# A change to a kernel

A Trainium2 kernel in raw Bass. Each change is traced through the code before it is run; then its result is given, and at the end why.

## The inputs

From the reference program:

~~~python
D_MODEL = 2048
BATCH = 1
SEQ = 256
DEPTH = 2
HEAD_DIM = 128
ROPE_THETA = 10000.0
NORM_EPS = 1e-6
A_HEADS = 8
A_WIDTH = A_HEADS * HEAD_DIM
DIL_CONFIGS = ((128, 1), (512, 4), (2048, 16))
B_HEADS = 4
B_VDIM = 2 * HEAD_DIM
B_WIDTH = B_HEADS * B_VDIM
Q_BLOCK = 128
C_HEADS = D_MODEL // HEAD_DIM
C_WIDTH = C_HEADS * HEAD_DIM
MOBA_BLOCK = 256
MOBA_TOPK = 3
MOBA_Q_CHUNK = 16
AB_IN = 3 * A_WIDTH + 3 * B_WIDTH + (A_WIDTH + B_WIDTH)
C_IN = 4 * C_WIDTH
N_AB = (DEPTH + 1) // 2
N_C = DEPTH // 2
DEPTH_2 = 1
GRID_W = 64
CTX_LEN = 256
EPS = 1e-6
D_SGU = D_MODEL // 4
SGU_HEADS = 4
SGU_HD = D_SGU // SGU_HEADS
SGU_CHUNK = 128
D_MLSTM = D_MODEL // 2
MLSTM_HEADS = 4
MLSTM_HD = D_MLSTM // MLSTM_HEADS
MLSTM_CHUNK = 128
QK_CONV = 3
D_POOL = D_MODEL // 4
POOL_WINDOWS = (2, 4, 8, 16)
POOL_GC = D_POOL // len(POOL_WINDOWS)
N_GATES = 2 * 2 * MLSTM_HEADS
OFF_U = 0
OFF_V = OFF_U + D_SGU
OFF_P = OFF_V + D_SGU
OFF_Q = OFF_P + D_POOL
OFF_O = OFF_Q + D_MLSTM
def setup_inputs(seed=0):
    out = dict(first_inputs(seed))
    for name, value in second_inputs(seed + 1).items():
        if name != "x":
            out[name + "_2"] = value
    return out
def setup_inputs(seed=0):
    import zlib
    import numpy as np
    out = dict(_drawn_inputs(seed))
    spreads = {}
    factors = {'norm_ab': 3.896,
     'subln_ab': 7.206,
     'norm_c': 8.0,
     'final_norm': 2.671,
     'ctx_2': 4.337,
     'c_ctx_2': 4.682,
     'ada_b_2': 2.958,
     'norm_mix_2': 4.111,
     'norm_ffn_2': 19.4,
     'sgu_norm_2': 8.0,
     'sgu_b_2': 4.645,
     'mlstm_norm_2': 41.325,
     'pool_scale_2': 3.379,
     'qk_conv_2': 3.021}
    for name, (base, spread) in spreads.items():
        noise = np.random.default_rng([zlib.crc32(name.encode()), seed]).standard_normal(out[name].shape)
        drawn = base * np.exp(spread * noise) if base else spread * noise
        out[name] = __import__('jax').numpy.asarray(drawn.astype(out[name].dtype))
    for name, factor in factors.items():
        out[name] = (out[name] * factor).astype(out[name].dtype)
    return out
~~~

## The kernel

This version passes the check below. Parts that the changes do not touch are left out, as marked.

~~~python
import math
from contextlib import ExitStack
import numpy as np
import concourse.bass as bass
from concourse import mybir
F32, F32R, BF16 = mybir.dt.float32, mybir.dt.float32r, mybir.dt.bfloat16
I32, U32 = mybir.dt.int32, mybir.dt.uint32
ALU, ACT, AX = mybir.AluOpType, mybir.ActivationFunctionType, mybir.AxisListType
P = 128
S = 256
T = S // P
D = 2048
K = D // P
HD = 128
EPS = 1e-6
NEG = -1e30
N = 512
KC = 2
Q = K // KC
RAW = 4
WS = 4
PRE = 4
GRID_W, WINDOWS = 64, (2, 4, 8, 16)
MH, MD = 4, 256
U_AT, V_AT, PL_AT, Q_AT, O_AT, K_AT, VM_AT, G_AT = 0, 512, 1024, 1536, 2560, 3584, 4608, 5632
PH, PK, NK = 8, 16, 128
DIL = ((128, 1), (512, 4), (2048, 16))
def shape_constants():
# ... lines 29 to 35 left out
    eye = np.eye(P, dtype=np.float32)
# ... lines 37 to 49 left out
def window_tables():
    rows, cols = S // GRID_W, GRID_W
# ... lines 52 to 61 left out
def kernel_body(nc, A, out):
    ctx = ExitStack()
    with ctx:
        BASE = 16512
        H_AT = BASE
        X_AT = H_AT + 65536
        XT_AT = X_AT + 16384
        RAW_AT = XT_AT + 32768
        WS_AT = RAW_AT + 32768
        C_AT = WS_AT + 32768
        cursor = [C_AT]
        def at(name, shape, offset, dt=F32):
            return nc.alloc_sbuf_tensor_at(name, shape, dt, offset=offset)
        def const(name, shape, dt=F32):
# ... lines 76 to 80 left out
        def sem(name):
            return ctx.enter_context(nc.semaphore(name))
        h = at("h", [P, T, 4 * D], H_AT)
        h_r = at("h_r", [P, T, 4 * D], H_AT, F32R)
        x = at("x", [P, T, D], X_AT)
        xt_hi = at("xt_hi", [P, K, S], XT_AT, F32R)
        xt_lo = at("xt_lo", [P, K, S], XT_AT + 16384, F32R)
        raw = at("raw", [P, RAW, KC, N], RAW_AT)
        w_hi = at("w_hi", [P, WS, N], WS_AT, F32R)
# ... lines 90 to 96 stand in the diff
        g_ab = const("g_ab", [P, K])
        g_c = const("g_c", [P, K])
        first_const = cursor[0]
        rope_cos = const("rope_cos_sb", [P, T, HD])
# ... lines 101 to 109 left out
        m_col = const("m_col", [P, 12, K])
# ... lines 111 to 114 left out
        mod = const("mod", [P, 3, K])
# ... lines 116 to 118 left out
        rot_at = cursor[0]
# ... lines 120 to 151 left out
        rows = {n: at(f"row_{n}", [MH, 2, S], XT_AT + 16384 + i * 2048) for i, n in enumerate(("i", "f", "b", "m", "a_true", "nm_true", "wk", "wp"))}
# ... lines 153 to 160 left out
        conv = [at(f"conv{i}", [P, S], WS_AT + 16640 + i * 1024) for i in range(2)]
        mlstm_g = at("mlstm_g", [P, 1024], WS_AT + 18688)
        square = at("square", [P, 1024], WS_AT + 22784)
        def state(d, hh, b):
            o = 5632 + (hh * 2 + b) * (MD + 1)
            return h[:, d, o:o + MD + 1]
        sgu_w = at("sgu_w_sb", [P, 4, P], WS_AT)
        sgu_g = at("sgu_g", [P, 512], WS_AT + 2048)
        pool_w = at("pool_w_sb", [P, 4, P], WS_AT + 4096)
# ... lines 170 to 178 stand in the diff
        pq_t = [at(f"pq_t{i}", [P, T, 4, P], H_AT + 24576 + i * 4096) for i in range(2)]
        less = [at(f"less{t}", [P, 4, NK], o) for t, o in ((0, WS_AT + 16384), (1, XT_AT + 26624))]
        cand = [at(f"cand{t}", [P, PH, 256], o) for t, o in ((0, WS_AT + 18432), (1, XT_AT + 2048))]
        less2 = [at(f"less2{t}", [P, 6, 256], o) for t, o in ((0, WS_AT + 26624), (1, XT_AT + 10240))]
        match = [at(f"match{t}", [P, PH * PK, 16], o) for t, o in ((0, WS_AT), (1, XT_AT + 16384))]
        top_v = at("top_v", [P, T, 16, 16], RAW_AT + 16384)
        top_i = at("top_i", [P, T, 16, 16], RAW_AT + 18432, U32)
        top_f = at("top_f", [P, T, 16, 16], RAW_AT + 20480)
        best_v = at("best_v", [P, T, PH, PK], RAW_AT + 22528)
# ... lines 188 to 194 left out
        count16 = at("count16_sb", [P, 16], RAW_AT + 30848)
        keys = at("keys", [P, 2, NK], RAW_AT + 31744)
# ... lines 197 to 200 left out
        count128 = const("count128_sb", [P, P])
# ... lines 202 to 222 left out
        bank = ctx.enter_context(nc.psum_tensor("bank", [P, 8, 512], F32))
        x_landed = [sem(f"x_landed{i}") for i in range(4)]
        eye_landed, c_landed, const_landed, aux_landed = (sem(n) for n in ("eye_landed", "c_landed", "const_landed", "aux_landed"))
        w_landed = [sem(f"w_landed{i}") for i in range(RAW)]
        out_stored = sem("out_stored")
        stage_done = sem("stage_done")
        passed, passed_pool = sem("passed"), sem("passed_pool")
        raw_used = sem("raw_used")
        hi_ready = sem("hi_ready")
        chunk_multiplied = sem("chunk_multiplied")
        ada_landed = [sem(f"ada_landed{i}") for i in range(2)]
        ada_used = sem("ada_used")
# ... lines 235 to 241 stand in the diff
            upd_weighed upd_multiplied upd_taken ml_weighted ml_scored ml_taken ml_mixed ml_exponent ml_exped ml_scaled
            mix_ready mix_multiplied mix_scaled mix_gelu mix_square out_root out_square full_ready part_copied part_rest part_low
            back_turned hf_stored pq_copied pq_turned keys_copied keys_scored gate_shifted gate_exped chosen chosen_turned
            rings_free half_spread halves_read placed one_hot weights_taken values_free indices_copied values_high values_split values_multiplied vw_high vw_low gelued wg_ready idx_ready mix_squared mix_varied mix_rooted z_weighed y_turned y_high y_low row_summed rows_cleared bias_row_landed row_multiplied x_scaled mod_ready gates_added decays_spread coefs_taken k_turned cols_taken"""
        (silu_done, acc_summed, row_taken, gates_multiplied, ml_a, ml_row, ml_exp, conv_turned, convolved, conv_silu, conv_scaled,
         upd_weighed, upd_multiplied, upd_taken, ml_weighted, ml_scored, ml_taken, ml_mixed, ml_exponent, ml_exped, ml_scaled,
         mix_ready, mix_multiplied, mix_scaled, mix_gelu, mix_square, out_root, out_square, full_ready, part_copied, part_rest, part_low,
         back_turned, hf_stored, pq_copied, pq_turned, keys_copied, keys_scored, gate_shifted, gate_exped, chosen, chosen_turned,
         rings_free, half_spread, halves_read, placed, one_hot, weights_taken, values_free, indices_copied, values_high, values_split, values_multiplied, vw_high, vw_low, gelued, wg_ready, idx_ready, mix_squared, mix_varied, mix_rooted, z_weighed, y_turned, y_high, y_low, row_summed, rows_cleared, bias_row_landed, row_multiplied, x_scaled, mod_ready, gates_added, decays_spread, coefs_taken, k_turned, cols_taken) = (sem(n) for n in names.split())
        rows_landed = [sem(f"rows_landed{i}") for i in range(4)]
        u_landed = [sem(f"u_landed{i}") for i in range(4)]
        v_landed = [sem(f"v_landed{i}") for i in range(4)]
        block = ctx.enter_context(nc.Block())
        plan = {}
# ... lines 256 to 265 left out
        weights.update(ctx=A["w_in_2"][0], lat=A["w_in_2"][0], mix_out=A["w_out_2"][0], wq=A["peer_wq_2"][0])
# ... lines 267 to 270 left out
        def end_of_stage(eng, who):
            stages[who] += 1
            eng.drain().then_inc(stage_done, 1)
            eng.wait_ge(stage_done, 3 * stages[who])
        def wide(ap, shape):
            return ap.broadcast_to(shape)
        def stream_sp(sp, g):
            w = weights[g["name"]].rearrange("(q k p) n -> q p k n", k=KC, p=P)
            def tile(n, dt):
                for q in range(Q):
                    c = g["c0"] + Q * n + q
                    sp.wait_ge(raw_used, KC * (c + 1))
                    sp.dma_start(raw[:, q % RAW, :, :], w[q][:, :, dt(n)]).then_inc(w_landed[q % RAW], 16)
# ... lines 284 to 293 left out
        def take_h(act, g, n, s):
            act.wait_ge(chunk_multiplied, PRE + g["c0"] * KC + K * (n + 1))
            act.sem_inc(passed, 1)
            for t in range(T):
                last = act.activation(h[:, t, bass.ds(n * N + g.get("to", 0), N)], bank[:, 2 * s + t, :], ACT.Copy)
            last.then_inc(evacuated, 1)
        def gemm_act(act, g, take=False):
            def tile(n, s, before=take):
                for kk in range(K):
                    if before and kk == WS:
                        take_h(act, g, n - 1, 1 - s)
                    q = kk // KC
                    if kk % KC == 0:
                        act.wait_ge(w_landed[q % RAW], 16 * (g["c0"] // RAW + Q // RAW * n + q // RAW + 1))
                    act.wait_ge(chunk_multiplied, PRE + g["c0"] * KC + K * n + kk - WS + 1)
                    act.activation(w_hi[:, kk % WS, :], raw[:, q % RAW, kk % KC, :], ACT.Copy).then_inc(hi_ready, 1)
            tile(0, 0, False)
            pairs_then_rest(act, g["n"], tile, 1)
            if take:
                take_h(act, g, g["n"] - 1, (g["n"] - 1) % 2)
                if g["n"] % 2:
                    act.sem_inc(evacuated, 1)
        def gemm_pe(pe, g):
            def tile(n, s):
                pe.wait_ge(evacuated, PRE + g["t0"] + n - 1)
                for kk in range(K):
                    pe.wait_ge(raw_used, RAW * KC + g["c0"] * KC + K * n + kk + 1)
                    for t in range(T):
                        o = bank[:, 2 * s + t, :]
                        a_hi, a_lo = xt_hi[:, kk, t * P:(t + 1) * P], xt_lo[:, kk, t * P:(t + 1) * P]
                        b_hi, b_lo = w_hi[:, kk % WS, :], w_lo[:, kk % WS, :]
# ... lines 325 to 327 left out
                    last.then_inc(chunk_multiplied, 1)
            pairs_then_rest(pe, g["n"], tile)
        def gemm_dve(dve, g, take=None):
            def evacuate(n, s):
                dve.wait_ge(chunk_multiplied, PRE + g["c0"] * KC + K * (n + 1))
                take(dve, n, s)
            def step(n, s, before=True):
                for kk in range(K):
                    dve.wait_ge(hi_ready, PRE + g["c0"] * KC + K * n + kk + 1)
                    dve.tensor_tensor(w_lo[:, kk % WS, :], raw[:, kk // KC % RAW, kk % KC, :],
                                      w_hi[:, kk % WS, :].bitcast(F32), ALU.subtract).then_inc(raw_used, 1)
# ... lines 339 to 344 left out
        GQ = K // 4
        NG = T * GQ
        def newton(dve, r, root, v, tmp):
            dve.reciprocal(r, root)
            dve.drain()
            dve.tensor_tensor(tmp, r, r, ALU.mult)
            dve.drain()
            dve.tensor_tensor(tmp, tmp, v, ALU.mult)
            dve.drain()
            dve.tensor_scalar(tmp, tmp, -0.5, 1.5, ALU.mult, ALU.add)
            dve.drain()
            dve.tensor_tensor(r, r, tmp, ALU.mult)
        def rstd_act(act, src, u):
            act.activation(xn[:, 0, :], src[:, 0, :], ACT.Square, accum_out=small[:, 0:1]).then_inc(act_step, 1)
            act.wait_ge(norm_step, PRE + 3 * u + 1)
            act.activation(small[:, 4:4 + T], small[:, 2:2 + T], ACT.Sqrt).then_inc(act_step, 1)
        def rstd_dve(dve, u, src):
            dve.tensor_tensor_reduce(xn[:, 1, :], src[:, 1, :], src[:, 1, :], 1.0, 0.0, ALU.mult, ALU.add, small[:, 1:2])
            dve.drain()
            dve.wait_ge(act_step, PRE + 2 * u + 1)
            dve.tensor_scalar(small[:, 2:2 + T], small[:, 0:T], 1.0 / D, EPS, ALU.mult, ALU.add).then_inc(norm_step, 1)
# ... lines 366 to 436 stand in the diff
                pe.wait_ge(evacuated, PRE + plan["ab_out"]["t0"] + i // 2 + 1)
            else:
                pe.wait_ge(x_landed[i // 2], 16)
            if i >= 2:
                pe.wait_ge(lo_written, PRE + NG * v + i - 1)
            for j in range(2):
                for t in range(T):
                    last = pe.transpose(bank[:, 4 + i % 2, (j * T + t) * P:(j * T + t + 1) * P],
                                        x[:, t, (2 * i + j) * P:(2 * i + j + 1) * P], eye[:, :])
            last.then_inc(blocks_turned, 1)
        def x_high_act(act, v, i):
            act.wait_ge(blocks_turned, PRE + NG * v + i + 1)
# ... lines 449 to 451 left out
            last.then_inc(hi_written, 1)
        def x_low_dve(dve, v, i):
            dve.wait_ge(hi_written, PRE + NG * v + i + 1)
# ... lines 455 to 458 left out
            last.then_inc(lo_written, 1)
        def layer_norm_pe(pe, v, s):
# ... lines 461 to 468 left out
            if s < K and s % 2 == 0:
                pe.wait_ge(lo_written, PRE + NG * v + s // 2 + 1)
        def layer_norm_act(act, v, s):
# ... lines 472 to 478 left out
            if s == 6:
                if v:
                    act.wait_ge(evacuated, PRE + plan["ab_out"]["t0"] + 4)
# ... lines 482 to 485 left out
                act.activation(h[:, 0, 6144:6144 + D], x[:, 0, :], ACT.Square, accum_out=small[:, 0:1]).then_inc(act_step, 1)
            if s == 13:
                act.wait_ge(norm_step, PRE + 3 * v + 1)
                act.activation(small[:, 4:4 + T], small[:, 2:2 + T], ACT.Sqrt).then_inc(act_step, 1)
            if s == K + WS:
                act.wait_ge(norm_step, PRE + 3 * v + 3)
        def layer_norm_dve(dve, v, s):
# ... lines 493 to 504 left out
            if s == 10:
                dve.wait_ge(act_step, PRE + 2 * v + 1)
                dve.tensor_scalar(small[:, 2:2 + T], small[:, 0:T], 1.0 / D, EPS, ALU.mult, ALU.add).then_inc(norm_step, 1)
# ... lines 508 to 511 left out
        def split_hi_act(act, g, s):
            q = s // KC
            if s % KC == 0:
                act.wait_ge(w_landed[q % RAW], 16 * (g["c0"] // RAW + q // RAW + 1))
            act.wait_ge(chunk_multiplied, PRE + g["c0"] * KC + s - WS + 1)
            act.activation(w_hi[:, s % WS, :], raw[:, q % RAW, s % KC, :], ACT.Copy).then_inc(hi_ready, 1)
        def split_lo_dve(dve, g, s):
            dve.wait_ge(hi_ready, PRE + g["c0"] * KC + s + 1)
            dve.tensor_tensor(w_lo[:, s % WS, :], raw[:, s // KC % RAW, s % KC, :],
                              w_hi[:, s % WS, :].bitcast(F32), ALU.subtract).then_inc(raw_used, 1)
        def multiply_pe(pe, g, s, n, kk, stationary):
            pe.wait_ge(raw_used, RAW * KC + g["c0"] * KC + s + 1)
            for t in range(T):
                o = bank[:, 2 * (n % 2) + t, :]
                a_hi, a_lo = stationary(kk, t)
                b_hi, b_lo = w_hi[:, s % WS, :], w_lo[:, s % WS, :]
                pe.matmul(o, a_hi, b_hi, start=kk == 0, stop=False, skip_group_check=True)
                pe.matmul(o, a_hi, b_lo, start=False, stop=False, skip_group_check=True)
                last = pe.matmul(o, a_lo, b_hi, start=False, stop=kk == K - 1, skip_group_check=True)
            last.then_inc(chunk_multiplied, 1)
        def xt_block(kk, t):
# ... lines 533 to 568 left out
        def modulate(dve, i, v, k, to, last=True):
# ... lines 570 to 649 left out
        def take_tile_act(act, L, n):
# ... lines 651 to 653 left out
            for t in range(T):
                last = act.activation(h[:, t, at_:at_ + N], bank[:, 2 * (n % 2) + t, :], ACT.Silu if n % 4 == 0 else ACT.Copy,
                                      scale=small[:, 6 + t:7 + t])
# ... lines 657 to 998 left out
        def sum_row_pe(pe, i):
            pe.wait_ge(bias_row_landed, 16 * (i - 1))
            pe.wait_ge(row_summed, i - 1)
            for c in range(4):
                last = pe.matmul(bank[:, 4 + c, :], ones[:, :], acc[i][:, c * 512:(c + 1) * 512], start=True, stop=True)
            last.then_inc(row_multiplied, 1)
        def take_row_act(act, i):
            act.wait_ge(row_multiplied, i + 1)
            act.activation(m_row[i][:, :].rearrange("p (c n) -> p c n", c=4), bank[:, 4:8, :], ACT.Copy).then_inc(row_taken, 1)
# ... lines 1008 to 1016 left out
        def block_high_act(act, v, g, scale, shift, high):
# ... lines 1018 to 1020 left out
            for j in range(4):
                k = g % GQ * 4 + j
                act.activation(xg[:, g % 2, j * P:(j + 1) * P], bank[:, 4 + g % 4, j * P:(j + 1) * P], ACT.Identity,
                               scale=scale[:, k:k + 1], bias=shift[:, k:k + 1])
# ... lines 1025 to 1253 left out
        def ctx_gates_pe(pe, t):
            if t == 0:
                pe.wait_ge(wg_ready, 2)
            for kk in range(K):
                a_hi, a_lo = ctx_block(kk, t)
# ... lines 1259 to 1278 left out
        def ctx_conv_dve(dve, i):
            src, dst = bank[:, 4 + i % 4, 0:S], conv_c[i % 2]
# ... lines 1281 to 1337 left out
        def gates_pe(pe, u):
            for t in range(T):
                for kk in range(K):
                    a_hi, a_lo = xt_hi[:, kk, t * P:(t + 1) * P], xt_lo[:, kk, t * P:(t + 1) * P]
# ... lines 1342 to 1364 left out
        def ml_rows_dve(dve, u):
            rows, r_, chunk = row_views(u)
# ... lines 1367 to 1419 left out
        def ml_rows_act(act, u, part):
            rows, r_, _ = row_views(u)
# ... lines 1422 to 1445 left out
        def conv_dve(dve, c0, out):
            for i, (_, _, _, b) in enumerate(conv_blocks(out)):
                src, dst = bank[:, i % 4, 0:S], conv[i % 2]
# ... lines 1449 to 1603 left out
        def mixers_act(act):
# ... lines 1605 to 1611 left out
            act.activation(small[:, 4:6], small[:, 2:4], ACT.Sqrt).then_inc(mix_gelu, 1)
# ... lines 1613 to 1636 left out
        def ml_out_act(act):
# ... lines 1638 to 1641 left out
            act.activation(small[:, 24:32], small[:, 16:24], ACT.Sqrt).then_inc(out_root, 1)
# ... lines 1643 to 1663 left out
        def mixed_column(kk):
            return U_AT + kk * P if kk < 4 else Q_AT + (kk - 4) * P if kk < 12 else PL_AT + (kk - 12) * P
        def take_gated(dve, n, s):
            for t in range(T):
                o = x[:, t, bass.ds(n * N, N)]
                b = bank[:, 2 * s + t, :]
                dve.drain()
                dve.tensor_tensor(gated[:, t, :], b, m_row[0][:, bass.ds(n * N, N)], ALU.mult)
# ... lines 1672 to 1757 stand in the diff
                    last = pe.transpose(bank[:, 4 + t, j * P:(j + 1) * P], h[:, t, kk * P:(kk + 1) * P], eye[:, :])
                last.then_inc(pq_turned, 1)
        def copy_pq_act(act, n):
            for t in range(T):
                act.wait_ge(pq_turned, T * n + t + 1)
# ... lines 1763 to 1782 stand in the diff
                dve.max(best[:, 0:8], values)
                yield
            dve.drain()
# ... lines 1786 to 1798 left out
        def key_lists(dve, n, t, js, left):
            dve.wait_ge(keys_copied, T * n + t + 1)
            return top16(dve, [(scores(n, t)[:, j, :], left[:, j, :], top_v[:, t, 4 * n + j, :], top_i[:, t, 4 * n + j, :]) for j in js])
        def best_keys(dve, n, t, half):
            for _ in key_lists(dve, n, t, (2, 3) if half else (0, 1), less[0]):
                pass
# ... lines 1805 to 1875 left out
        def choose_later_dve(dve):
            yield from key_lists(dve, WQ["n"] - 1, 1, range(4), less[1])
            yield from best_pairs(dve, 1, range(4))
            yield from best_pairs(dve, 1, range(4, PH))
            yield from name_experts(dve, 1)
        def gate_exp_act(act, t):
            act.wait_ge(gate_shifted, t + 1)
# ... lines 1883 to 1888 stand in the diff
            for i in range(2):
                last = pe.transpose(b[:, (2 + i) * P:(3 + i) * P], side[:, t, i, :], eye[:, :])
            last.then_inc(chosen_turned, 1)
# ... lines 1892 to 1952 left out
        def experts_act(act):
            def take(g, t, b):
                act.wait_ge(placed, PRE + 4 * g + 4)
                act.sem_inc(passed, 1)
                act.activation(placed_w[t][:, :, bass.ds(4 * g - t * P, 4)], bank[:, 4 + b, :].rearrange("p (j c) -> p c j", j=4),
                               ACT.Copy).then_inc(weights_taken, 1)
# ... lines 1959 to 2038 left out
        def values_act(act):
            def four(m, first):
                for j in range(4):
# ... lines 2042 to 2048 left out
                    for c in range(4):
                        act.wait_ge(values_multiplied, 2 * PRE + 4 * b + c - 3)
                        act.activation(w_hi[:, c, :], v_raw[j][:, c * N:(c + 1) * N], ACT.Copy).then_inc(values_high, 1)
            passes_of_blocks(act, four)
        def values_dve(dve):
            def four(m, first):
                for j in range(4):
# ... lines 2056 to 2063 left out
                    for c in range(4):
                        dve.wait_ge(values_high, PRE + 4 * b + c + 1)
                        dve.tensor_tensor(w_lo[:, c, :], v_raw[j][:, c * N:(c + 1) * N], w_hi[:, c, :].bitcast(F32), ALU.subtract).then_inc(values_split, 1)
# ... lines 2067 to 2074 left out
        def values_pe(pe):
            def four(m, first):
                for j in range(4):
                    b = 4 * m + j
                    pe.wait_ge(vw_low, PRE + b + 1)
                    for c in range(4):
                        pe.wait_ge(values_split, PRE + 4 * b + c + 1)
                        for t in range(T):
                            o = bank[:, 4 * t + c, :]
                            a_hi, a_lo = vw_hi[:, j % 2, t * P:(t + 1) * P], vw_lo[:, j % 2, t * P:(t + 1) * P]
# ... lines 2085 to 2089 left out
        def pe_program(pe):
            pe.sem_inc(chunk_multiplied, PRE)
# ... lines 2092 to 2110 left out
            unit_pe(pe, 0)
            end_of_stage(pe, "pe")
            update_pe(pe, 16, 0)
            end_of_stage(pe, "pe")
# ... lines 2115 to 2129 stand in the diff
            end_of_stage(pe, "pe")
            values_pe(pe)
            end_of_stage(pe, "pe")
            end_of_stage(pe, "pe")
        def act_program(act):
            for s_ in (hi_ready, act_step, hi_written, qk_copied, exped, p_copied, gelued, weights_taken, values_high, vw_high):
                act.sem_inc(s_, PRE)
            act.dma_start(eye[:, :], A["eye"]).then_inc(eye_landed, 16)
            act.dma_start(g_ab[:, :], A["norm_ab"]).then_inc(eye_landed, 16)
# ... lines 2139 to 2143 left out
            for dst, src in ((sgu_w, "sgu_w_2"), (pool_w, "pool_w_2")):
                act.dma_start(dst[:, :, :], A[src]).then_inc(aux_landed, 16)
            act.dma_start(windows[:, :, :, :], A["windows"]).then_inc(aux_landed, 16)
            act.dma_start(sgu_g[:, :], A["sgu_norm_2"].partition_broadcast(P)).then_inc(aux_landed, 16)
            act.dma_start(pool_g[:, :], A["pool_scale_2"].partition_broadcast(P)).then_inc(aux_landed, 16)
# ... lines 2149 to 2154 left out
            act.dma_start(mlstm_g[:, :], A["mlstm_norm_2"].partition_broadcast(P)).then_inc(aux_landed, 16)
# ... lines 2156 to 2158 left out
            end_of_stage(act, "act")
            update_act(act, 16, 0)
            end_of_stage(act, "act")
            unit_act(act, 1)
# ... lines 2163 to 2182 stand in the diff
            end_of_stage(act, "act")
            act.dma_start(last_w[:, :], A["norm_final_2"].partition_broadcast(P)).then_inc(aux_landed, 16)
            rstd_act(act, x, 6)
            end_of_stage(act, "act")
        def dve_program(dve):
            dve.sem_inc(raw_used, RAW * KC)
            dve.sem_inc(halves_read, 2 * PRE)
            for s_ in (evacuated, norm_step, lo_written, roped, shifted, weighed, mix_taken, one_hot, values_split, vw_low, ada_used):
# ... lines 2191 to 2212 left out
            end_of_stage(dve, "dve")
            update_dve(dve, 16, 0)
            end_of_stage(dve, "dve")
            unit_dve(dve, 1)
# ... lines 2217 to 2223 stand in the diff
                n, kk = s // K, s % K
                split_lo_dve(dve, g, s)
                if n and kk == WS - 1:
                    dve.wait_ge(chunk_multiplied, PRE + g["c0"] * KC + K * n)
                    take_gated(dve, n - 1, (n - 1) % 2)
                if s % 5 == 1 and s < 60:
                    modulate(dve, 84 + s // 5, 0, 4 + s // 5, 3)
# ... lines 2231 to 2242 stand in the diff
            experts_dve(dve)
            end_of_stage(dve, "dve")
            dve.sem_inc(values_free, 1)
            values_dve(dve)
            end_of_stage(dve, "dve")
            rstd_dve(dve, 6, x)
# ... lines 2249 to 2252 left out
        aux_ready, aux_summed, ctx_landed, keys_landed = (sem(n) for n in ("aux_ready", "aux_summed", "ctx_landed", "keys_landed"))
# ... lines 2254 to 2302 left out
def kernel(**inputs):
# ... lines 2304 to 2307 left out
    A = {k: nc.dram_tensor(f"in_{k}", v.shape, mybir.dt.from_np(v.dtype), kind="ExternalInput").ap() for k, v in arrays.items()}
# ... lines 2309 to 2312 left out
~~~

## The check

Each version is built for the chip and then run in the instruction-level simulator with its race detector on. The run must end, and the outputs must be finite and agree with the reference within bounds. A version can fail by a data race, a semaphore race, a deadlock, NaN or inf, wrong values, a read of memory that it has not written, or a refusal by the build. The simulator fills memory that was never written with NaN and refuses most reads of bytes that still belong to an earlier tile.

## Change 1, to the kernel above

~~~diff
--- before.py
+++ after.py
@@ -90,7 +90,6 @@
         w_lo = at("w_lo", [P, WS, N], WS_AT + 8192, F32R)
         ada_ring = at("ada_ring", [P, 2, D], RAW_AT + 16384)
         xn = at("xn", [P, T, D], WS_AT)
-        xf = at("xf", [P, 2, 4 * P], H_AT + 8192)
         eye = const("eye_sb", [P, P])
         ones = const("ones", [P, P])
         small = const("small", [P, 64])
@@ -170,9 +169,11 @@
         pool_g = at("pool_g", [P, 512], WS_AT + 6144)
         windows = at("windows_sb", [P, T, 4, S], WS_AT + 8192)
         pooled = [at(f"pooled{i}", [P, S], WS_AT + 16384 + i * 1024) for i in range(4)]
-        full = at("full", [P, K, S], H_AT + 8192)
+        full = at("full", [P, K, S], first_const)
+        diag = at("diag", [P, T, P], rot_at)
+        junk = at("junk", [P, N], WS_AT + 28672)
         parts = at("parts", [P, T, 3, D], H_AT + 40960, BF16)
-        rest = at("rest", [P, 2, 512], WS_AT)
+        rest = at("rest", [P, 2, 512], RAW_AT + 24576)
         hf_rows = nc.dram_tensor("hf_rows", (3, S, D), BF16, kind="Internal").ap()
         key_s = [at(f"key_s{t}", [P, 16, NK], H_AT + 8192 + t * 8192) for t in range(T)]
         key_tail = at("key_tail", [P, 4, NK], XT_AT)
@@ -235,7 +236,7 @@
         evacuated = sem("evacuated")
         norm_step, act_step = sem("norm_step"), sem("act_step")
         blocks_turned, hi_written, lo_written = sem("blocks_turned"), sem("hi_written"), sem("lo_written")
-        second_ready, part_scaled = sem("second_ready"), sem("part_scaled")
+        second_ready = sem("second_ready")
         roped, qk_turned, qk_copied, scored, shifted = sem("roped"), sem("qk_turned"), sem("qk_copied"), sem("scored"), sem("shifted")
         exped, weighed, p_turned, p_copied, mixed, mix_taken = (sem(n) for n in ("exped", "weighed", "p_turned", "p_copied", "mixed", "mix_taken"))
         names = """silu_done acc_summed row_taken gates_multiplied ml_a ml_row ml_exp conv_turned convolved conv_silu conv_scaled
@@ -366,71 +367,27 @@
             dve.wait_ge(act_step, PRE + 2 * u + 2)
             newton(dve, small[:, 6:6 + T], small[:, 4:4 + T], small[:, 2:2 + T], small[:, 62:62 + T])
             dve.drain().then_inc(norm_step, 1)
-        def normalise_dve(dve, u, src):
-            rstd_dve(dve, u, src)
-            dve.tensor_scalar(xn[:, 0, :], src[:, 0, :], small[:, 6:7], None, ALU.mult).then_inc(norm_step, 1)
-        def normalise_act(act, src, u):
-            rstd_act(act, src, u)
-            act.wait_ge(norm_step, PRE + 3 * u + 2)
-            act.activation(xn[:, 1, :], src[:, 1, :], ACT.Copy, scale=small[:, 7:8]).then_inc(second_ready, 1)
-        def turn_pe(pe, v, src, rows, column=lambda kk: kk * P):
-            if rows:
-                pe.wait_ge(norm_step, rows)
-            ring = 3 if rows else 4
+        def turn_pe(pe, v, src, column):
             for g in range(NG):
                 t = g // GQ
-                if g >= ring:
-                    pe.wait_ge(lo_written, PRE + NG * v + g - ring + 1)
-                if g == GQ and rows:
-                    pe.wait_ge(second_ready, {5: 5}[v])
+                if g >= 4:
+                    pe.wait_ge(lo_written, PRE + NG * v + g - 3)
                 for j in range(4):
                     kk = (g % GQ) * 4 + j
-                    o = bank[:, g % 3 + 4 * (j // 2), j % 2 * P:(j % 2 + 1) * P] if rows else bank[:, g % 4, j * P:(j + 1) * P]
-                    last = pe.transpose(o, src[:, t, column(kk):column(kk) + P], eye[:, :])
+                    last = pe.transpose(bank[:, g % 4, j * P:(j + 1) * P], src[:, t, column(kk):column(kk) + P], eye[:, :])
                 last.then_inc(blocks_turned, 1)
         def group(xt, g):
             return xt[:, (g % GQ) * 4:(g % GQ) * 4 + 4, (g // GQ) * P:(g // GQ + 1) * P]
         def turned(g):
             return bank[:, g % 4, :].rearrange("p (k n) -> p k n", k=4)
-        def turn_act(act, v, scaled):
+        def turn_act(act, v):
             for g in range(NG):
                 act.wait_ge(blocks_turned, PRE + NG * v + g + 1)
-                src = turned(g)
-                if scaled:
-                    (scale, shift), s0 = scaled
-                    if g >= 2:
-                        act.wait_ge(lo_written, PRE + NG * v + g - 1)
-                    for j in range(2):
-                        k = g % GQ * 4 + j
-                        act.activation(xf[:, g % 2, j * P:(j + 1) * P], bank[:, g % 3, j * P:(j + 1) * P], ACT.Identity,
-                                       scale=scale[:, k:k + 1], bias=0.0 if shift is None else shift[:, k:k + 1])
-                    act.drain()
-                    act.wait_ge(part_scaled, s0 + g + 1)
-                    src = xf[:, g % 2, :].rearrange("p (k n) -> p k n", k=4)
-                act.activation(group(xt_hi, g), src, ACT.Copy).then_inc(hi_written, 1)
-        def turn_dve(dve, v, scaled):
-            def low(g):
-                src = xf[:, g % 2, :].rearrange("p (k n) -> p k n", k=4) if scaled else turned(g)
+                act.activation(group(xt_hi, g), turned(g), ACT.Copy).then_inc(hi_written, 1)
+        def turn_dve(dve, v):
+            for g in range(NG):
                 dve.wait_ge(hi_written, PRE + NG * v + g + 1)
-                dve.tensor_tensor(group(xt_lo, g), src, group(xt_hi, g).bitcast(F32), ALU.subtract).then_inc(lo_written, 1)
-            for g in range(NG):
-                if scaled:
-                    (scale, shift), s0 = scaled
-                    f = xf[:, g % 2, 2 * P:].rearrange("p (k n) -> p k n", k=2)
-                    c = slice(g % GQ * 4 + 2, g % GQ * 4 + 4)
-                    dve.drain()
-                    dve.wait_ge(blocks_turned, PRE + NG * v + g + 1)
-                    last = dve.tensor_tensor(f, bank[:, 4 + g % 3, 0:2 * P].rearrange("p (k n) -> p k n", k=2), wide(scale[:, c].unsqueeze(2), [P, 2, P]), ALU.mult)
-                    if shift is not None:
-                        dve.drain()
-                        last = dve.tensor_tensor(f, f, wide(shift[:, c].unsqueeze(2), [P, 2, P]), ALU.add)
-                    last.then_inc(part_scaled, 1)
-                    if g:
-                        low(g - 1)
-                else:
-                    low(g)
-            if scaled:
-                low(NG - 1)
+                dve.tensor_tensor(group(xt_lo, g), turned(g), group(xt_hi, g).bitcast(F32), ALU.subtract).then_inc(lo_written, 1)
         LATE = (38, 42, 46, 50, 55, 59)
         def x_turn_pe(pe, v, i):
             if v:
@@ -1672,86 +1629,158 @@
                 dve.drain()
                 last = dve.tensor_tensor(o, gated[:, t, :], o, ALU.add)
             last.then_inc(evacuated, 1)
-        def hf_dve(dve):
-            dve.tensor_tensor(full[:, :, :], xt_hi[:, :, :].bitcast(F32), xt_lo[:, :, :].bitcast(F32), ALU.add)
-            dve.drain().then_inc(full_ready, 1)
-            for g in range(NG):
-                t, c = g // GQ, slice((g % GQ) * 512, (g % GQ) * 512 + 512)
-                dve.wait_ge(part_copied, 2 * g + 1)
-                dve.tensor_tensor(rest[:, g % 2, :], bank[:, g % 4, :], parts[:, t, 0, c], ALU.subtract).then_inc(part_rest, 1)
-                dve.wait_ge(part_copied, 2 * g + 2)
-                dve.tensor_tensor(parts[:, t, 2, c], rest[:, g % 2, :], parts[:, t, 1, c], ALU.subtract).then_inc(part_low, 1)
-        def hf_act(act):
-            for g in range(NG):
-                t, c = g // GQ, slice((g % GQ) * 512, (g % GQ) * 512 + 512)
-                act.wait_ge(back_turned, g + 1)
-                act.activation(parts[:, t, 0, c], bank[:, g % 4, :], ACT.Copy).then_inc(part_copied, 1)
-                act.wait_ge(part_rest, g + 1)
-                act.activation(parts[:, t, 1, c], rest[:, g % 2, :], ACT.Copy).then_inc(part_copied, 1)
+        def mix_gemm_act(act):
+            g = plan["mix_out"]
+            for s in range(4 * K):
+                n, kk = s // K, s % K
+                if n and kk == 9:
+                    square_tile_act(act, n - 1)
+                if s == 60:
+                    act.activation(small[:, 58:59], ones[:, 0:1], ACT.Sqrt)
+                split_hi_act(act, g, s)
+            square_tile_act(act, 3)
+        def square_tile_act(act, n):
+            act.wait_ge(evacuated, PRE + plan["mix_out"]["t0"] + n + 1)
+            for t in range(T):
+                last = act.activation(junk[:, :], x[:, t, n * N:(n + 1) * N], ACT.Square, accum_out=small[:, 16 + 4 * t + n:17 + 4 * t + n])
+            if n == 3:
+                last.then_inc(act_step, 1)
+                act.wait_ge(norm_step, PRE + 16)
+                act.activation(small[:, 4:4 + T], small[:, 2:2 + T], ACT.Sqrt).then_inc(act_step, 1)
+        def ffn_rms_dve(dve):
+            dve.wait_ge(act_step, PRE + 11)
+            dve.tensor_reduce(small[:, 0:T], small[:, 16:24].rearrange("p (t n) -> p t n", t=T), AX.X, ALU.add)
+            dve.drain()
+            dve.tensor_scalar(small[:, 2:2 + T], small[:, 0:T], 1.0 / D, EPS, ALU.mult, ALU.add).then_inc(norm_step, 1)
+            dve.wait_ge(act_step, PRE + 12)
+            newton(dve, small[:, 6:6 + T], small[:, 4:4 + T], small[:, 2:2 + T], small[:, 62:62 + T])
+            dve.drain()
+            for t in range(T):
+                last = dve.tensor_scalar(diag[:, t, :], eye[:, :], small[:, 6 + t:7 + t], None, ALU.mult)
+            last.then_inc(norm_step, 2)
+        def ffn_turn_pe(pe, i):
+            if i == 0:
+                pe.wait_ge(norm_step, PRE + 18)
+            if i >= 2:
+                pe.wait_ge(lo_written, PRE + NG * 5 + i - 1)
+            for j in range(2):
+                for t in range(T):
+                    last = pe.matmul(bank[:, 4 + i % 2, (j * T + t) * P:(j * T + t + 1) * P],
+                                     x[:, t, (2 * i + j) * P:(2 * i + j + 1) * P], diag[:, t, :], start=True, stop=True)
+            last.then_inc(blocks_turned, 1)
+        def ffn_high_act(act, i):
+            act.wait_ge(blocks_turned, PRE + NG * 5 + i + 1)
+            for j in range(2):
+                k = 2 * i + j
+                act.activation(full[:, k, :], bank[:, 4 + i % 2, j * S:(j + 1) * S], ACT.Identity, scale=mod[:, 2, k:k + 1], bias=m_col[:, 3, k:k + 1])
+            act.drain()
+            act.activation(xt_hi[:, 2 * i:2 * i + 2, :], full[:, 2 * i:2 * i + 2, :], ACT.Copy).then_inc(hi_written, 1)
+        def ffn_low_dve(dve, i):
+            dve.wait_ge(hi_written, PRE + NG * 5 + i + 1)
+            dve.tensor_tensor(xt_lo[:, 2 * i:2 * i + 2, :], full[:, 2 * i:2 * i + 2, :], xt_hi[:, 2 * i:2 * i + 2, :].bitcast(F32),
+                              ALU.subtract).then_inc(lo_written, 1)
+        def part_columns(g):
+            return g // GQ, slice((g % GQ) * 512, (g % GQ) * 512 + 512)
+        def part_turn_pe(pe, g):
+            t = g // GQ
+            if g >= 2:
+                pe.wait_ge(part_rest, g - 1)
+            for j in range(4):
+                last = pe.transpose(bank[:, 6 + g % 2, j * P:(j + 1) * P], full[:, (g % GQ) * 4 + j, t * P:(t + 1) * P], eye[:, :])
+            last.then_inc(back_turned, 1)
+        def part_high_act(act, g):
+            t, c = part_columns(g)
+            act.wait_ge(back_turned, g + 1)
+            act.activation(parts[:, t, 0, c], bank[:, 6 + g % 2, :], ACT.Copy).then_inc(part_copied, 1)
+        def part_rest_dve(dve, g):
+            t, c = part_columns(g)
+            dve.wait_ge(part_copied, 2 * g + 1)
+            dve.tensor_tensor(rest[:, g % 2, :], bank[:, 6 + g % 2, :], parts[:, t, 0, c], ALU.subtract).then_inc(part_rest, 1)
+        def part_middle_act(act, g):
+            t, c = part_columns(g)
+            act.wait_ge(part_rest, g + 1)
+            act.activation(parts[:, t, 1, c], rest[:, g % 2, :], ACT.Copy).then_inc(part_copied, 1)
+        def part_low_dve(dve, g):
+            t, c = part_columns(g)
+            dve.wait_ge(part_copied, 2 * g + 2)
+            dve.tensor_tensor(parts[:, t, 2, c], rest[:, g % 2, :], parts[:, t, 1, c], ALU.subtract).then_inc(part_low, 1)
+        def store_parts_act(act):
             act.wait_ge(part_low, NG)
             for i in range(3):
                 act.dma_start(hf_rows[i].rearrange("(t p) d -> p t d", p=P), parts[:, :, i, :]).then_inc(hf_stored, 16)
-        def hf_pe(pe):
-            pe.wait_ge(full_ready, 1)
-            for g in range(NG):
-                t = g // GQ
-                if g >= 4:
-                    pe.wait_ge(part_low, g - 3)
-                for j in range(4):
-                    last = pe.transpose(bank[:, g % 4, j * P:(j + 1) * P], full[:, (g % GQ) * 4 + j, t * P:(t + 1) * P], eye[:, :])
-                last.then_inc(back_turned, 1)
+            act.dma_start(count128[:, :], A["count128"]).then_inc(keys_landed, 16)
         WQ = plan["wq"]
+        PART_AT = 18
         def wq_pe(pe):
-            for n in range(WQ["n"]):
-                pe.wait_ge(evacuated, PRE + WQ["t0"] + n - 1)
-                for kk in range(K):
-                    if n and kk == 2:
-                        keys_turn_pe(pe, n - 1)
-                    if n and kk == 5:
-                        keys_score_pe(pe, n - 1)
-                    pe.wait_ge(raw_used, RAW * KC + WQ["c0"] * KC + K * n + kk + 1)
-                    for t in range(T):
-                        o = bank[:, 2 * (n % 2) + t, :]
-                        a_hi, a_lo = xt_hi[:, kk, t * P:(t + 1) * P], xt_lo[:, kk, t * P:(t + 1) * P]
-                        b_hi, b_lo = w_hi[:, kk % WS, :], w_lo[:, kk % WS, :]
-                        pe.matmul(o, a_hi, b_hi, start=kk == 0, stop=False)
-                        pe.matmul(o, a_hi, b_lo, start=False, stop=False)
-                        last = pe.matmul(o, a_lo, b_hi, start=False, stop=kk == K - 1)
-                    last.then_inc(chunk_multiplied, 1)
+            ffn_turn_pe(pe, 0)
+            ffn_turn_pe(pe, 1)
+            for s in range(4 * K):
+                n, kk = s // K, s % K
+                if kk == 0:
+                    pe.wait_ge(evacuated, PRE + WQ["t0"] + n - 1)
+                if s % 2 == 0 and s <= 10:
+                    ffn_turn_pe(pe, s // 2 + 2)
+                if s < K and s % 2 == 0:
+                    pe.wait_ge(lo_written, PRE + NG * 5 + s // 2 + 1)
+                if n and kk == 2:
+                    keys_turn_pe(pe, n - 1)
+                if n and kk == 5:
+                    keys_score_pe(pe, n - 1)
+                if PART_AT <= s < PART_AT + 4 * NG and (s - PART_AT) % 4 == 0:
+                    part_turn_pe(pe, (s - PART_AT) // 4)
+                multiply_pe(pe, WQ, s, n, kk, xt_block)
             keys_turn_pe(pe, WQ["n"] - 1)
             keys_score_pe(pe, WQ["n"] - 1)
+            pe.wait_ge(keys_copied, T * WQ["n"])
+            pe.wait_ge(part_rest, NG)
+            sum_row_pe(pe, 3)
         def wq_act(act):
-            for n in range(WQ["n"]):
-                for kk in range(K):
-                    if n and kk == WS:
-                        take_h(act, WQ, n - 1, (n - 1) % 2)
-                    if n and kk == 7:
-                        copy_pq_act(act, n - 1)
-                    if n and kk == 11:
-                        copy_keys_act(act, n - 1)
-                    q = kk // KC
-                    if kk % KC == 0:
-                        act.wait_ge(w_landed[q % RAW], 16 * (WQ["c0"] // RAW + Q // RAW * n + q // RAW + 1))
-                    act.wait_ge(chunk_multiplied, PRE + WQ["c0"] * KC + K * n + kk - WS + 1)
-                    act.activation(w_hi[:, kk % WS, :], raw[:, q % RAW, kk % KC, :], ACT.Copy).then_inc(hi_ready, 1)
+            for s in range(4 * K):
+                n, kk = s // K, s % K
+                if s == 0:
+                    ffn_high_act(act, 0)
+                if s % 2 == 0 and s <= 12:
+                    ffn_high_act(act, s // 2 + 1)
+                if n and kk == WS:
+                    take_h(act, WQ, n - 1, (n - 1) % 2)
+                if n and kk == 7:
+                    copy_pq_act(act, n - 1)
+                if n and kk == 11:
+                    copy_keys_act(act, n - 1)
+                g = (s - PART_AT - 5) // 4
+                if 0 <= g < NG and (s - PART_AT) % 4 == 1:
+                    part_high_act(act, g)
+                if 0 <= g < NG and (s - PART_AT) % 4 == 3:
+                    part_middle_act(act, g)
+                if s == PART_AT + 4 * NG + 8:
+                    store_parts_act(act)
+                split_hi_act(act, WQ, s)
             take_h(act, WQ, WQ["n"] - 1, (WQ["n"] - 1) % 2)
             copy_pq_act(act, WQ["n"] - 1)
             copy_keys_act(act, WQ["n"] - 1)
+            take_row_act(act, 1)
         def wq_dve(dve):
-            dve.wait_ge(keys_landed, 48)
-            for n in range(WQ["n"]):
-                for kk in range(K):
-                    dve.wait_ge(hi_ready, PRE + WQ["c0"] * KC + K * n + kk + 1)
-                    dve.tensor_tensor(w_lo[:, kk % WS, :], raw[:, kk // KC % RAW, kk % KC, :],
-                                      w_hi[:, kk % WS, :].bitcast(F32), ALU.subtract).then_inc(raw_used, 1)
-                    if n > 1 and kk in (2, 5):
-                        best_keys(dve, n - 2, 1, kk == 5)
-                    if n and kk in (12, 15):
-                        best_keys(dve, n - 1, 0, kk == 15)
+            dve.wait_ge(keys_landed, 32)
+            for s in range(4 * K):
+                n, kk = s // K, s % K
+                if s == 0:
+                    ffn_low_dve(dve, 0)
+                if s % 2 == 0 and s <= 12:
+                    ffn_low_dve(dve, s // 2 + 1)
+                g = (s - PART_AT - 6) // 4
+                if 0 <= g < NG and (s - PART_AT) % 4 == 2:
+                    part_rest_dve(dve, g)
+                if 0 <= g < NG and (s - PART_AT) % 4 == 0:
+                    part_low_dve(dve, g)
+                split_lo_dve(dve, WQ, s)
+                if n > 1 and kk in (2, 5):
+                    best_keys(dve, n - 2, 1, kk == 5)
+                if n and kk in (12, 15):
+                    best_keys(dve, n - 1, 0, kk == 15)
         def keys_turn_pe(pe, n):
             pe.wait_ge(evacuated, PRE + WQ["t0"] + n + 1)
             if n:
-                pe.wait_ge(pq_copied, T * n)
+                pe.wait_ge(keys_copied, T * n)
             for t in range(T):
                 for j in range(4):
                     kk = 4 * n + j
@@ -1763,20 +1792,18 @@
                 act.activation(pq_t[n % 2][:, t, :, :], bank[:, 4 + t, :].rearrange("p (k n) -> p k n", k=4), ACT.Copy).then_inc(pq_copied, 1)
         def keys_score_pe(pe, n):
             if n == 0:
-                pe.wait_ge(keys_landed, 48)
+                pe.wait_ge(keys_landed, 32)
             for t in range(T):
                 pe.wait_ge(pq_copied, T * n + t + 1)
-                if n:
-                    pe.wait_ge(keys_copied, T * (n - 1) + t + 1)
                 for j in range(4):
-                    last = pe.matmul(bank[:, 6 + t, j * P:(j + 1) * P], pq_t[n % 2][:, t, j, :], keys[:, j % 2, :], start=True, stop=True)
+                    last = pe.matmul(bank[:, 4 + t, j * P:(j + 1) * P], pq_t[n % 2][:, t, j, :], keys[:, j % 2, :], start=True, stop=True)
                 last.then_inc(keys_scored, 1)
         def scores(n, t):
             return key_tail[:, :, :] if (n, t) == (3, 1) else key_s[t][:, 4 * n:4 * n + 4, :]
         def copy_keys_act(act, n):
             for t in range(T):
                 act.wait_ge(keys_scored, T * n + t + 1)
-                act.activation(scores(n, t), bank[:, 6 + t, :].rearrange("p (k n) -> p k n", k=4), ACT.Copy).then_inc(keys_copied, 1)
+                act.activation(scores(n, t), bank[:, 4 + t, :].rearrange("p (k n) -> p k n", k=4), ACT.Copy).then_inc(keys_copied, 1)
         def top16(dve, lists):
             dve.drain()
             for values, left, best, where in lists:
@@ -1883,6 +1910,8 @@
             act.activation(gate_f[:, t, :], gate_f[:, t, :], ACT.Exp).then_inc(gate_exped, 1)
         def choose_turn_pe(pe, t):
             pe.wait_ge(chosen, t + 1)
+            if t == 0:
+                pe.wait_ge(row_taken, 2)
             b = bank[:, 6 + t, :]
             pe.transpose(b[:, 0:P], expert_f[:, t, :], eye[:, :])
             pe.transpose(b[:, P:2 * P], gate_f[:, t, :], eye[:, :])
@@ -2115,15 +2144,9 @@
             unit_pe(pe, 1)
             end_of_stage(pe, "pe")
             end_of_stage(pe, "pe")
-            turn_pe(pe, 4, h, 0, mixed_column)
+            turn_pe(pe, 4, h, mixed_column)
             end_of_stage(pe, "pe")
             gemm_pe(pe, plan["mix_out"])
-            end_of_stage(pe, "pe")
-            turn_pe(pe, 5, xn, PRE + 18)
-            end_of_stage(pe, "pe")
-            hf_pe(pe)
-            sum_row_pe(pe, 3)
-            end_of_stage(pe, "pe")
             wq_pe(pe)
             choose_turn_pe(pe, 0)
             experts_pe(pe)
@@ -2163,20 +2186,14 @@
             end_of_stage(act, "act")
             ml_out_act(act)
             end_of_stage(act, "act")
-            turn_act(act, 4, None)
+            turn_act(act, 4)
             end_of_stage(act, "act")
-            gemm_act(act, plan["mix_out"])
-            end_of_stage(act, "act")
-            normalise_act(act, x, 5)
-            turn_act(act, 5, ((mod[:, 2, :], m_col[:, 3, :]), 0))
-            end_of_stage(act, "act")
-            hf_act(act)
-            take_row_act(act, 1)
-            end_of_stage(act, "act")
-            for dst, src in ((keys, "peer_keys_2"), (count16, "count16"), (count128, "count128")):
+            for dst, src in ((keys, "peer_keys_2"), (count16, "count16")):
                 act.dma_start(dst[:, :] if len(dst.shape) == 2 else dst[:, :, :], A[src]).then_inc(keys_landed, 16)
+            mix_gemm_act(act)
             wq_act(act)
             gate_exp_act(act, 0)
+            act.wait_ge(keys_landed, 48)
             experts_act(act)
             end_of_stage(act, "act")
             values_act(act)
@@ -2217,7 +2234,7 @@
             end_of_stage(dve, "dve")
             ml_out_dve(dve)
             end_of_stage(dve, "dve")
-            turn_dve(dve, 4, None)
+            turn_dve(dve, 4)
             end_of_stage(dve, "dve")
             g = plan["mix_out"]
             for s in range(4 * K):
@@ -2231,12 +2248,7 @@
             dve.drain().then_inc(row_summed, 1)
             dve.wait_ge(chunk_multiplied, PRE + g["c0"] * KC + K * 4)
             take_gated(dve, 3, 1)
-            end_of_stage(dve, "dve")
-            normalise_dve(dve, 5, x)
-            turn_dve(dve, 5, ((mod[:, 2, :], m_col[:, 3, :]), 0))
-            end_of_stage(dve, "dve")
-            hf_dve(dve)
-            end_of_stage(dve, "dve")
+            ffn_rms_dve(dve)
             wq_dve(dve)
             choose_dve(dve)
             dve.sem_inc(rings_free, 1)
~~~

### Trace

1. The diff, hunk by hunk.
 - `xf` goes.
 - `full` moves to `first_const`. `diag` is new at `rot_at`, `junk` is new at WS_AT+28672, and `rest` moves to RAW_AT+24576.
 - Semaphore `part_scaled` goes.
 - `normalise_*` and the scaled branch of `turn_*` go; `turn_pe` keeps banks 0-3.
 - `mix_gemm_act`, `square_tile_act` and `ffn_rms_dve` are new (`small`, `junk`, `act_step`, `norm_step`).
 - `ffn_turn_pe`/`ffn_high_act` use banks 4-5, and `part_turn_pe`/`part_high_act`/`part_rest_dve` banks 6-7.
 - `wq_*` is interleaved with these. Key turns and scores share banks 4-5. `keys_landed` waits become 32.
 - `choose_turn_pe` gains a `row_taken` wait.
 - In the programs several stages go on all three engines. The `keys` and `count16` DMAs move ahead of `mix_gemm_act`, and `count128` goes into `store_parts_act`.

2. Do the norm counters still fit? Unit 5 formerly used `act_step` PRE+11 and PRE+12 and `norm_step` PRE+16 to PRE+18. Now `square_tile_act(3)` gives PRE+11 and its Sqrt PRE+12. `ffn_rms_dve` gives PRE+16, then `last.then_inc(norm_step, 2)` gives PRE+18. `rstd_*` with u=6 then expects PRE+13 and PRE+19, so the numbers agree. The columns `small[:, 16 + 4 * t + n]` are 16..23, and the reduce reads 16:24; all eight are written.

3. Is the `ffn_turn` arithmetic right? `pe.matmul(..., x block, diag[:, t, :], start=True, stop=True)` gives x.T times a diagonal of rstd, so each row's column is scaled. The four starts in one bank accumulate nothing; the Trainium skill's PSUM page says `first_mm` clears bits, not data, so earlier columns survive.

4. Can the ffn ring deadlock? PE turns 0 and 1, then i=2 at s=0 (waits low 0), i=5 at s=6 (waits low 3), i=7 at s=10 (waits low 5). ACT does high 0 and 1 at s=0, high 5 at s=8 and high 7 at s=12; DVE matches. Before high 7, ACT has issued `split_hi` 11, which needs chunk 7 done. PE's s=10 needs splits 0..9, which ACT and DVE have already issued. PE at s=14 waits for low 7, issued at DVE s=12. No cycle. Turn i reuses bank 4+i%2 after low i-2, which followed high i-2.

5. Parts: turn g is at s=18+4g. High 0 is at ACT s=23, rest 0 at DVE s=24, middle 0 at ACT s=25, low 0 at DVE s=26. Turn 2 at s=26 waits `part_rest` 1, already issued. Rest 2 at s=32 follows low 0, which waited for middle 0. The last low is at s=54, and the store at s=58 waits `part_low` 8. `parts` spans H_AT+40960 to 65536, clear of `take_h` on tile 1 (up to 40960), `key_s` and `pq_t`. Ordered.

6. Keys in banks 4-5: `keys_score_pe` waits `pq_copied`, so the turned data has been read before the scores land. The next `keys_turn_pe(n)` waits `keys_copied` T*n. `sum_row_pe(3)` takes banks 4-7 after `keys_copied` 8 and `part_rest` 8. `choose_turn_pe(0)` waits `row_taken` 2 before banks 6-7. No bank meets two engines.

7. `full` takes 16*256*4 = 16384 bytes from `first_const`. Whether `m_col`, `mod` or an accumulator lies under it depends on lines 101-118 and others left out; no finding rests there. `junk` ends at WS_AT+30720. `w_hi` and `w_lo` end at 16384, and `less2[0]`, which overlaps `junk`, belongs to later DVE work behind the `act_step` wait.

8. `rest` at RAW_AT+24576 to 28672 lies in `ada_ring`, `[P, 2, D]` at RAW_AT+16384: slot 0 is 16384..24576, slot 1 is 24576..32768. `rest` is first written in wq at s=24, after the DVE's last `modulate` and the `dve.drain()` behind it, so ring reads there are over.

9. What of the moved DMAs? `keys` is at RAW_AT+31744, 1024 bytes, ending exactly at 32768; `count16` is at RAW_AT+30848, 64 bytes. Both lie wholly inside slot 1. They used to be issued after several `end_of_stage` barriers following the mix gemm. Now `act.dma_start(...).then_inc(keys_landed, 16)` comes right after the turn-4 stage and before `mix_gemm_act`, with no wait on `ada_used` or `row_summed`.

10. Is the ring live then? In the same stage the DVE runs `if s % 5 == 1 and s < 60: modulate(dve, 84 + s // 5, 0, 4 + s // 5, 3)`: s=1 gives i=84, k=4; s=6 gives 85; s=56 gives i=95, k=15. Afterwards `dve.drain().then_inc(row_summed, 1)` releases the sum of `acc[3]`. So twelve ring entries, a row block k each, are consumed during the mix gemm, with two `ada_landed` semaphores and `ada_used` for two slots. The body of `modulate` and the SP's loads are left out, but names, shape and index agree: i=85, 87, ..., 95 use slot 1, D*4 = 8192 bytes, filling it. With two slots, the load for 95 can be issued only after 93 is used, at s=46.

11. Does any line order the `keys` load against those? The preceding stage barrier covers ACT, DVE and PE work before the gemm; it cannot cover loads for 87..95, which await uses inside the gemm. `keys_landed` gates only wq's readers. The Trainium skill's DMA page says that DMAs on the 16 engines are not ordered except by waiting on a completion semaphore. So an ACT-queue write to the last 1024 bytes of slot 1 is unordered with the ring's writes and with the DVE's reads in `modulate`. On most schedules the ring would also overwrite `keys` before scoring.

12. Weighing: counters, banks and interleaving close; the overlap of `keys`/`count16` with ring slot 1 does not. Wrong scores would follow, but the detector would meet the unordered accesses in the mix stage first. The left-out ring loads are the only doubt. The forecast is a data race in SBUF.

Verdict before the run: it fails with a data race (chance of passing: 14 in 100).

### Result

The version failed with a data race.

~~~text
RaceCondition: Single-core race (core 0)
WRITE(keys_190) without proper synchronization with prior op WRITE(ada_ring_57) that updates ada_landed1 to 688, but this WRITE only waited on ada_landed1 >= 672. Both are SDMA packets (numbered per (queue, engine) ring, over the whole run, in the order their producers registered them): prior is packets on SWDGE queue 0 (qPoolDynamic) engines 0,1,2,3,4,5,6,7,8,9,10,11,12,13,14,15 (#99 on engine 0); current is packets on HWDGE queue of Activation (qActDynamicHW) engines 0,1,2,3,4,5,6,7,8,9,10,11,12,13,14,15 (#16 on engine 0): different DMA queues, and nothing but a waited semaphore orders packe [cut]
Prior Instruction I-20243 :  PL DMACopy wait:S[ada_used]>=88 out=[dt.float32@ada_ring_57_set+2048:[[4096, 128], [1, 2048]]] in=[dt.float32@in_ada_w_2_set+7874560:[[12288, 128], [1, 2048]]] queue=qPoolDynamic mode=Copy oob_is_err=True cce_op=AluOpType.bypass single_packet=False ant_dge_precooked=False  update:S[ada_landed1]+=16
Current Instruction I-18206 : ACT DMACopy wait:S[stage_done]>=27 out=[dt.float32@keys_190_set:[[256, 128], [1, 256]]] in=[dt.float32@in_peer_keys_2_set:[[256, 128], [1, 256]]] queue=qActDynamicHW mode=Copy oob_is_err=True cce_op=AluOpType.bypass single_packet=False ant_dge_precooked=True  update:S[keys_landed]+=16
~~~

## Trying a fix

Steps 9 to 11 found this fault: `keys_190` is written on `stage_done>=27` alone, while the load of `ada_ring_57` into slot 1 raises `ada_landed1` to 688. Both moved loads need the DVE's last ring read first, which `row_summed` 2 marks.

~~~diff
--- before.py
+++ after.py
@@ -2189,7 +2189,8 @@
             turn_act(act, 4)
             end_of_stage(act, "act")
+            mix_gemm_act(act)
+            act.wait_ge(row_summed, 2)
             for dst, src in ((keys, "peer_keys_2"), (count16, "count16")):
                 act.dma_start(dst[:, :] if len(dst.shape) == 2 else dst[:, :, :], A[src]).then_inc(keys_landed, 16)
-            mix_gemm_act(act)
             wq_act(act)
             gate_exp_act(act, 0)
~~~

Every ring load is read by a `modulate` before the drain that raises `row_summed`, so both writes follow the ring. The DVE needs no key before that point, and its wait for `keys_landed` 32 comes after `ffn_rms_dve`, so no cycle arises. The risk lies in faults hidden so far: left-out constants under `full`, left-out tiles under `junk`, or a DVE reader of `count128` without a wait for 48. A pass is more likely than not. Chance of passing: 69 in 100.

The patched version failed with a data race.

~~~text
RaceCondition: Single-core race (core 0)
WRITE(junk_162) without proper synchronization with prior op WRITE(junk_162) which is Activation instruction #1465, but this WRITE is only synchronized with Activation instructions through #1460.
Prior Instruction I-18270 : ACT Activation wait:S[evacuated]>=61 out=[dt.float32@junk_162_set:[[512, 128], [1, 512]], dt.float32@small_61_set+16:[[64, 128], [1, 1]]] in=[dt.float32@x_51_set:[[4096, 128], [1, 512]], 0, 1, 0] func=ActivationFunctionType.Square 
Current Instruction I-18271 : ACT Activation out=[dt.float32@junk_162_set:[[512, 128], [1, 512]], dt.float32@small_61_set+20:[[64, 128], [1, 1]]] in=[dt.float32@x_51_set+2048:[[4096, 128], [1, 512]], 0, 1, 0] func=ActivationFunctionType.Square 
~~~

### A second try, on top of the first

The run stops in `square_tile_act` at n = 0, before the moved loads. The report on `keys_190` no longer comes first, but whether that patch suffices is still open; this is a second fault that the first one hid. Both instructions come from one loop: t = 0 writes all 512 columns of `junk` and `small` column 16, and t = 1 writes the same `junk` with column 20. The prior is Activation instruction #1465, and the current write is synchronized only through #1460. No line stands between the two activations. The change introduced this loop with one shared scratch tile. A repair can let each write finish before the next. `act.drain()` at the head of the body does so within a tile and between tiles, as `ffn_high_act` does before its dependent copy, and needs no space.

~~~diff
--- before.py
+++ after.py
@@ -1643,4 +1643,5 @@
             act.wait_ge(evacuated, PRE + plan["mix_out"]["t0"] + n + 1)
             for t in range(T):
+                act.drain()
                 last = act.activation(junk[:, :], x[:, t, n * N:(n + 1) * N], ACT.Square, accum_out=small[:, 16 + 4 * t + n:17 + 4 * t + n])
             if n == 3:
~~~

The drain makes all eight writes of `junk` follow one another, and it changes no semaphore count and waits on no other engine, so it cannot deadlock. The moved loads after `row_summed` 2 are now reached for the first time. What remains are the left-out neighbours of `full`, `diag` and `junk`, and readers of `count128` on other engines than ACT. The printed counts and rings close, so a pass is likelier than a further fault. Chance of passing: 72 in 100.

The patched version passed the check.

The pass shows both reported races gone and this use of `full` and `diag` accepted. It does not prove either hunk alone, and the patched version was not run on a chip. Both faults are cured. That a `modulate` reads all ring loads before the drain is a guess at left-out lines. The key loads lose their overlap with the mix gemm; they could stand before `square_tile_act(act, 3)`. Where it stands, `act.wait_ge(row_summed, 2)` adds no order: `square_tile_act(act, 3)` has already waited for the `evacuated` of `take_gated(dve, 3, 1)`, which follows that drain. The move behind `mix_gemm_act(act)` is what cures. A `junk` plane per t would also part the two writes.

## Why change 1 failed

The first rule comes from the message and from the Trainium skill's DMA page: only a waited semaphore orders DMAs of different queues. The load that the message names is the 43rd of slot 1, entry 85, and the stage barrier proves only the 42nd. Before the change, three `end_of_stage` calls after the ring's last use protected the two key loads.

A chip would be harmed: later ring loads, through entry 95, write over `keys`, or `keys` corrupts a ring entry still to be read.

The second rule comes from the second message: the check asks that, of two ScalarE writes to the same bytes, the first be proved complete by a wait or a drain before the second, because it does not take issue order alone as completion. The change brought in `junk` and had both passes over t write it. No printed line reads `junk`, so the `accum_out` sums, which go to separate columns, do not depend on which write lands last.

The trace in hindsight. The forecast was right. Steps 9 to 11 decided it, by placing `keys` in slot 1 and finding no wait on `ada_used`.

Step 10 is false in "the SP's loads": the message shows I-20243 on PL, queue qPoolDynamic. What step 11 says of the loads for 87..95 holds, but the reported pair has entry 85's load, which it does not name: that load awaits only the use of entry 83, before the gemm, and the barrier does not prove it landed. Step 11's "`keys_landed` gates only wq's readers" is too narrow: the change adds `act.wait_ge(keys_landed, 48)` before `experts_act`, though that wait orders nothing against the ring.

The trace missed the second fault. Step 7 checked where `junk` ends, and step 2 that the columns of `small` are distinct; neither asked what orders the two writes of `junk` within one tile.

The ring loads were left out. The message prints the one for entry 85, with its wait `ada_used>=88`; that those for 87 to 95 follow the same pattern during the mix gemm is inferred from it. Step 7's question of what lies under `full` was open; the patched version keeps `full` at `first_const`. The overlap of `rest` in step 8 also stays there.

To carry over. When a DMA is moved ahead of removed stage barriers, compare its destination bytes with every aliased ring, and count which ring loads the remaining wait proves landed. Check also that a new scratch tile is not written twice by one engine with nothing in between.
